# A change to a kernel

A Trainium2 kernel in Tile. Each change is traced through the code before it is run; then its result is given, and at the end why.

## The inputs

From the reference program:

~~~python
D_MODEL = 1024
BATCH = 1
SEQ = 1024
DEPTH = 2
N_EVEN = (DEPTH + 1) // 2
N_ODD = DEPTH // 2
SSD_HEADS = 16
SSD_HEAD_DIM = 64
SSD_INNER = SSD_HEADS * SSD_HEAD_DIM
SSD_GROUPS = 4
SSD_STATE = 128
SSD_CONV = 4
SSD_CONV_PAD = (2, 1)
SSD_CHUNK = 128
SSD_XBC = SSD_INNER + 2 * SSD_GROUPS * SSD_STATE
SC_WIDTH = 1024
SC_CONV = 3
MLA_HEADS = 8
MLA_Q_RANK = 256
MLA_KV_RANK = 128
MLA_NOPE = 64
MLA_ROPE = 32
MLA_V = 64
MLA_WIDTH = MLA_HEADS * MLA_V
ROPE_THETA = 10000.0
ATTN_BLOCK = 128
ATTN_SCALE = (MLA_NOPE + MLA_ROPE) ** -0.5
POOL_WINDOWS = (2, 4, 8, 16)
POOL_GROUP = 128
POOL_WIDTH = POOL_GROUP * len(POOL_WINDOWS)
EPS = 1e-5
ALPHA = (2 * DEPTH) ** 0.25
BETA = (8 * DEPTH) ** -0.25
EVEN_SIZES = (SSD_INNER, SSD_XBC, 2 * SSD_HEADS, SC_WIDTH, SC_WIDTH, SC_WIDTH, SC_WIDTH)
ODD_SIZES = (MLA_Q_RANK, MLA_KV_RANK, MLA_ROPE, MLA_WIDTH, POOL_WIDTH, POOL_WIDTH)
EVEN_PROJ = sum(EVEN_SIZES)
ODD_PROJ = sum(ODD_SIZES)
EVEN_OUT = SSD_INNER + SC_WIDTH
~~~

The reference program's inputs, by name, type and shape:

~~~text
x: float32 [1, 1024, 1024]
positions: int32 [1, 1024]
ev_w_in: float32 [1, 1024, 7200]
ev_conv_w: float32 [1, 4, 2048]
ev_conv_b: float32 [1, 2048]
ev_a_log: float32 [1, 2, 16]
ev_dt_bias: float32 [1, 2, 16]
ev_d_skip: float32 [1, 2, 16]
ev_norm_g: float32 [1, 1024]
ev_sc_conv_w: float32 [1, 3, 1024]
ev_w_out: float32 [1, 2048, 1024]
ev_ln_g: float32 [1, 1024]
ev_ln_b: float32 [1, 1024]
od_w_in: float32 [1, 1024, 1952]
od_q_norm_g: float32 [1, 256]
od_w_uq: float32 [1, 256, 768]
od_kv_norm_g: float32 [1, 128]
od_w_ukv: float32 [1, 128, 1024]
od_pool_w: float32 [1, 4, 128, 128]
od_pool_scale: float32 [1, 512]
od_w_out: float32 [1, 1024, 1024]
od_ln_g: float32 [1, 1024]
od_ln_b: float32 [1, 1024]
~~~

## The kernel

This version passes the check below. Parts that the changes do not touch are left out, as marked.

~~~python
from contextlib import ExitStack
import numpy as np
import concourse.bass as bass
import concourse.tile as tile
from concourse import mybir
from concourse._compat import with_exitstack
F32 = mybir.dt.float32
F32R = mybir.dt.float32r
I32 = mybir.dt.int32
AF = mybir.ActivationFunctionType
ALU = mybir.AluOpType
AX = mybir.AxisListType
PSUM = bass.MemoryType.PSUM
DRAM = bass.MemoryType.DRAM
P = 128
S = 1024
D = 1024
KD = D // P
HALF = 512
NB = S // P
G = 4
# ... lines 22 to 27 left out
def col_range(key):
    kd = key[0]
    if kd == "X":
        return 1024 + 128 * key[1]
    if kd == "B":
        return 2048 + 128 * key[1]
    if kd == "C":
        return 2560 + 128 * key[1]
    if kd == "br":
        return 3104 + 1024 * key[1] + 128 * key[2]
    raise KeyError(key)
def wtile(inputs, key):
    kd = key[0]
    w0 = np.asarray(inputs["ev_w_in"])[0]
    if kd == "Z":
        t = w0[512 * key[2]:512 * key[2] + 512, 256 * key[1]:256 * key[1] + 256]
        return t.reshape(4, P, 256).transpose(1, 0, 2).reshape(P, 1024)
    if kd == "O":
        return np.asarray(inputs["ev_w_out"])[0][128 * key[1]:128 * key[1] + 128]
    if kd == "I":
        t = np.asarray(inputs["od_w_in"])[0][:, key[1]:key[1] + 128]
    else:
        c = col_range(key)
# ... lines 51 to 63 stand in the diff
    def tile_steps(key):
        return [("fm", key, kk) for kk in range(KD)]
    def to_front(keys):
        n = 0
        while n < len(queue) and queue[n][2] != 0:
            n += 1
        queue[n:n] = [s for key in keys for s in tile_steps(key)]
    def pull(n):
        for _ in range(min(n, len(queue))):
            ops.append(queue.pop(0))
    for key in (("B", 0), ("C", 0), ("X", 0), ("X", 1)):
        queue += tile_steps(key)
# ... lines 76 to 82 stand in the diff
        ops.append(("z0", g))
        pull(FB)
        for c in range(NB):
            ops.append(("p2", g, c))
            ops.append(("z", g, c))
            pull(F2)
            if (g, c) == ROPE_AT:
                ops.append(("rope",))
            if c > 0:
                ops.append(("p2s", g, c - 1))
# ... lines 93 to 117 stand in the diff
    for op in main_plan():
        if op[0] == "z0":
            seq += [("Z", op[1], 0), ("Z", op[1], 1)]
        elif op[0] == "fm" and op[2] == 0:
            seq.append(op[1])
    seq += [("O", kk) for h in range(2) for kk in range(2 * KD)]
    seq += [("I", c) for c in ODD_ORDER]
# ... lines 125 to 131 stand in the diff
def pack(inputs):
    f = lambda n: np.asarray(inputs[n])
    x = f("x")[0]
    w = f("ev_w_in")[0]
    w1 = f("od_w_in")[0]
    tiles = [wtile(inputs, key) for key in weight_index()]
    vec = np.zeros((P, V_N), x.dtype)
    cw = f("ev_conv_w")[0]
    vec[:, V_CONVW:V_CONVW + 64] = cw.reshape(4, 16, P).transpose(2, 1, 0).reshape(P, 64)
    vec[:, V_CONVB:V_CONVB + 16] = f("ev_conv_b")[0].reshape(16, P).T
    vec[:, V_SCW:V_SCW + 24] = f("ev_sc_conv_w")[0].reshape(3, 8, P).transpose(2, 1, 0).reshape(P, 24)
    vec[:, V_NG:V_NG + 8] = f("ev_norm_g")[0].reshape(8, P).T
    vec[:, V_QG:V_QG + 2] = f("od_q_norm_g")[0].reshape(2, P).T
    vec[:, V_KVG:V_KVG + 1] = f("od_kv_norm_g")[0].reshape(1, P).T
    vec[:, V_PS:V_PS + 4] = f("od_pool_scale")[0].reshape(4, P).T
    vec[:32, V_DTB] = f("ev_dt_bias")[0].reshape(32)
    c = np.ascontiguousarray
    ident = np.eye(P, dtype=np.float32)
    up = np.triu(np.ones((P, P), np.float32))
    sgn = up - up.T
    consts = np.concatenate([ident, up, up.T, sgn, ident + np.float32(1)], axis=1)
    inv = np.zeros((4, 16), np.float32)
    for gi, win in enumerate(POOL_W):
        for e in range(16):
            pos = e if e < 8 else S - 16 + e
            lo, hi = max(pos - win // 2, 0), min(pos + win - win // 2, S)
# ... lines 158 to 163 left out
        "wt": c(np.stack(tiles)),
# ... lines 165 to 180 left out
def fl(ap):
    return ap.rearrange("p a b -> p (a b)")
def bc_last(ap, n):
    s = list(ap.shape)
    return ap.unsqueeze(len(s)).broadcast_to(s + [n])
def bc_mid(ap, axis, n):
    s = list(ap.shape)
    return ap.unsqueeze(axis).broadcast_to(s[:axis] + [n] + s[axis:])
class Weights:
# ... lines 190 to 199 stand in the diff
            self.raw[i] = raw
# ... lines 201 to 207 stand in the diff
            hi = self.pool.tile([P, 1024], F32R, name="whi", tag="whi", bufs=3)
            lo = self.pool.tile([P, 1024], F32R, name="wlo", tag="wlo", bufs=3)
            nc.scalar.copy(out=hi, in_=raw)
            nc.vector.tensor_tensor(out=lo, in0=raw, in1=hi.bitcast(F32), op=ALU.subtract)
# ... lines 212 to 217 stand in the diff
        self.split(i + 1 + self.ahead)
        self.used += 1
        return self.out.pop(i)
class K:
    pass
def setup(k):
    nc, tc, ctx, a = k.nc, k.tc, k.ctx, k.a
    k.const = ctx.enter_context(tc.tile_pool(name="const", bufs=1))
    k.big = ctx.enter_context(tc.tile_pool(name="big", bufs=8))
    k.dram = ctx.enter_context(tc.tile_pool(name="dr", bufs=1, space=DRAM))
    cs = k.const.tile([P, 640], F32, name="consts")
    k.ident, k.up, k.lo, k.sgn, k.onei = (cs[:, 128 * i:128 * i + 128] for i in range(5))
    k.vec = k.const.tile([P, V_N], F32, name="vec")
    def load_consts():
        nc.sync.dma_start(out=k.vec, in_=a["vec"])
# ... lines 233 to 236 left out
    k.ssq = k.const.tile([P, NB, G], F32, name="ssq")
    k.pa = ctx.enter_context(tc.tile_pool(name="psa", bufs=2, space=PSUM))
    k.pb = ctx.enter_context(tc.tile_pool(name="psb", bufs=4, space=PSUM))
def big(k, name):
    return k.big.tile([P, 4096], F32R, name=name, tag="big")
def view(t, n):
    return t.rearrange("p (a b) -> p a b", a=n)
# ... lines 244 to 252 left out
def rope_tables(k, tmp):
    nc, a = k.nc, k.a
    V = nc.vector
# ... lines 256 to 262 left out
    V.tensor_copy(out=posf, in_=posi)
    rest = t("ang")
    V.tensor_tensor(out=view(rest, NB), in0=bc_last(posf, 16), in1=bc_mid(invf, 1, NB), op=ALU.mult)
# ... lines 266 to 268 left out
    acc = t("racc")
    def turns(nn, v):
        V.tensor_scalar(out=nn, in0=v, scalar1=float(1.0 / two_pi), scalar2=mag, op0=ALU.mult, op1=ALU.add)
        V.tensor_scalar(out=nn, in0=nn, scalar1=mag, scalar2=None, op0=ALU.subtract)
    nn = t("rnn")
    for i, sh in enumerate((18, 6, None)):
# ... lines 275 to 289 left out
        V.scalar_tensor_tensor(out=ph, in0=nn, scalar=-P1, in1=ph, op0=ALU.mult, op1=ALU.add)
# ... lines 291 to 302 left out
        V.scalar_tensor_tensor(out=acc, in0=nn, scalar=-pc, in1=acc, op0=ALU.mult, op1=ALU.add)
    lim = 3.1415925
    V.tensor_scalar(out=acc, in0=acc, scalar1=lim, scalar2=-lim, op0=ALU.min, op1=ALU.max)
    V.scalar_tensor_tensor(out=nn, in0=acc, scalar=-1.0, in1=acc, op0=ALU.mult, op1=ALU.max)
    V.tensor_scalar(out=nn, in0=nn, scalar1=-1.0, scalar2=float(np.float32(np.pi / 2)), op0=ALU.mult, op1=ALU.add)
    nc.scalar.activation(out=k.sin2[:, :, 16:32], in_=view(acc, NB), func=AF.Sin)
    nc.scalar.activation(out=k.cos2[:, :, 0:16], in_=view(nn, NB), func=AF.Sin)
    V.tensor_copy(out=k.cos2[:, :, 16:32], in_=k.cos2[:, :, 0:16])
    V.tensor_scalar(out=k.sin2[:, :, 0:16], in0=k.sin2[:, :, 16:32], scalar1=-1.0, scalar2=None, op0=ALU.mult)
def mm3(nc, out, shi, slo, mhi, mlo, start, stop):
    nc.tensor.matmul(out, shi, mhi, start=start, stop=False)
    nc.tensor.matmul(out, shi, mlo, start=False, stop=False)
    nc.tensor.matmul(out, slo, mhi, start=False, stop=stop)
def mm6(nc, outs, shi, slo, mhis, mlos, start, stop):
    for out, mhi, mlo in zip(outs, mhis, mlos):
        nc.tensor.matmul(out, shi, mhi, start=start, stop=False)
        nc.tensor.matmul(out, shi, mlo, start=False, stop=False)
    for out, mhi in zip(outs, mhis):
        nc.tensor.matmul(out, slo, mhi, start=False, stop=stop)
def halves(t):
    return [t[:, 0:HALF], t[:, HALF:2 * HALF]]
# ... lines 324 to 328 left out
def dt_chain(k, tp, dtT):
    nc, a, sp = k.nc, k.a, k.dts_pool
    V = nc.vector
# ... lines 332 to 336 left out
    V.tensor_tensor(out=k.dsum, in0=dsk[:, 0:16], in1=dsk[:, 16:32], op=ALU.add)
# ... lines 338 to 343 left out
    X, e, s, s2, p = t("dx"), t("de"), t("dsv"), t("ds2"), t("dp")
    pv = view(pt, NB)
    nc.scalar.copy(out=view(X, NB), in_=pv[:, :, 0:32])
    V.tensor_tensor(out=view(X, NB), in0=pv[:, :, 32:64], in1=view(X, NB), op=ALU.add)
    V.scalar_tensor_tensor(out=e, in0=X, scalar=-1.0, in1=X, op0=ALU.mult, op1=ALU.max)
    nc.scalar.activation(out=e, in_=e, func=AF.Exp, scale=-1.0)
    V.tensor_scalar(out=s, in0=e, scalar1=2.0, scalar2=None, op0=ALU.add)
    V.reciprocal(out=s, in_=s)
    V.tensor_tensor(out=s, in0=s, in1=e, op=ALU.mult)
    V.tensor_tensor(out=s2, in0=s, in1=s, op=ALU.mult)
    V.tensor_scalar(out=p, in0=s2, scalar1=1.0 / 17.0, scalar2=None, op0=ALU.mult)
    for j in range(7, 0, -1):
        V.scalar_tensor_tensor(out=p, in0=p, scalar=1.0 / (2 * j + 1), in1=s2, op0=ALU.add, op1=ALU.mult)
    V.scalar_tensor_tensor(out=p, in0=p, scalar=1.0, in1=s, op0=ALU.add, op1=ALU.mult)
    V.tensor_scalar(out=X, in0=X, scalar1=0.0, scalar2=None, op0=ALU.max)
    dt = t("dt")
    V.scalar_tensor_tensor(out=dt, in0=p, scalar=2.0, in1=X, op0=ALU.mult, op1=ALU.add)
    da = t("da")
    V.scalar_tensor_tensor(out=view(da, NB), in0=view(dt, NB), scalar=-1.0, in1=bc_mid(aexp, 1, NB), op0=ALU.mult, op1=ALU.mult)
# ... lines 363 to 376 left out
    nc.scalar.copy(out=k.cs, in_=cp[:, 0:256])
# ... lines 378 to 380 left out
    V.tensor_tensor(out=dec, in0=cp[:, 256:512], in1=k.cs, op=ALU.subtract)
    nc.scalar.activation(out=dec, in_=dec, func=AF.Exp)
    V.tensor_scalar(out=dt, in0=dt, scalar1=0.25, scalar2=None, op0=ALU.mult)
    V.tensor_tensor(out=k.dw, in0=dec, in1=dt, op=ALU.mult)
    dtv = view(dt, NB)
    V.tensor_scalar(out=dt, in0=dt, scalar1=0.5, scalar2=None, op0=ALU.mult)
    V.tensor_tensor(out=k.dtb, in0=dtv[:, :, 0:16], in1=dtv[:, :, 16:32], op=ALU.add)
    V.tensor_tensor(out=k.dtd, in0=dtv[:, :, 0:16], in1=dtv[:, :, 16:32], op=ALU.subtract)
    k.crow = k.dram.tile([NB, 2, 16 * P], F32, name="crow")
    rowT = big(k, "rowT").bitcast(F32)[:32, 0:NB * P].rearrange("p (c l) -> p c l", c=NB)
    for q in range(2):
        rp = k.pb.tile([P, 512], F32, name="rps", tag="pb")
        for c in range(4):
            nc.tensor.transpose(out=rp[:32, P * c:P * c + P], in_=k.cs[:, 32 * (4 * q + c):32 * (4 * q + c) + 32], identity=k.ident)
        nc.scalar.copy(out=fl(rowT[:, 4 * q:4 * q + 4]), in_=rp[:32])
    nc.sync.dma_start(out=k.crow.rearrange("c d (h l) -> (d h) c l", l=P), in_=rowT)
def split(nc, hi, lo, src, lo_eng, scale=None):
    if scale is None:
        nc.scalar.copy(out=hi, in_=src)
        lo_eng.tensor_tensor(out=lo, in0=src, in1=hi.bitcast(F32), op=ALU.subtract)
    else:
        nc.scalar.mul(out=hi, in_=src, mul=scale)
        nc.vector.scalar_tensor_tensor(out=lo, in0=src, scalar=scale, in1=hi.bitcast(F32), op0=ALU.mult, op1=ALU.subtract)
def layer0_main(k):
    nc, tc, a = k.nc, k.tc, k.a
    V, A, GP, PE = nc.vector, nc.scalar, nc.gpsimd, nc.tensor
    W = k.W
# ... lines 408 to 434 stand in the diff
            W.load(1)
# ... lines 436 to 445 stand in the diff
    k.sin2 = k.const.tile([P, NB, 32], F32, name="sin2")
    tp = cs4 = dw4 = ecs4 = et4 = None
    def op_dt():
        nonlocal tp, cs4, dw4, ecs4, et4
        dt_finish()
        dctx.close()
# ... lines 452 to 458 stand in the diff
        return cvp.tile([P, 512], F32, name=name, tag="cv", bufs=CVB)
    def t1(name, dt=F32):
        return tp.tile([P, 256], dt, name=name, tag="t1", bufs=4)
    groups = [dict() for _ in range(G)]
    def conv_half(ps, idx, dst, h):
        w = lambda j: k.vec[:, V_CONVW + 4 * idx + j:V_CONVW + 4 * idx + j + 1]
        lo = HALF * h
        acc = cv("cacc")
        A.activation(out=acc, in_=ps[:, lo:lo + HALF], func=AF.Identity, bias=k.vec[:, V_CONVB + idx:V_CONVB + idx + 1], scale=w(2))
        for j, sh in ((1, -1), (0, -2), (3, 1)):
            a0 = -sh if h == 0 and sh < 0 else 0
            a1 = HALF - sh if h == 1 and sh > 0 else HALF
            V.scalar_tensor_tensor(out=acc[:, a0:a1], in0=ps[:, lo + a0 + sh:lo + a1 + sh], scalar=w(j), in1=acc[:, a0:a1], op0=ALU.mult, op1=ALU.add)
        th = cv("cth")
        A.activation(out=th, in_=acc, func=AF.Tanh, scale=0.5)
        if dst is None:
            dst = acc
# ... lines 476 to 481 stand in the diff
            g, j = key[1] // 2, key[1] % 2
            st = groups[g]
            if j == 0 and "xfm" not in st:
                st["xfm"] = view(big(k, "xfm").bitcast(F32), 4)
            for h in range(2):
                conv_half(ps, key[1], st["xfm"][:, j, HALF * h:HALF * h + HALF], h)
        elif kd in ("B", "C"):
            g, q = key[1], "BC".index(kd)
            st = groups[g]
            if "xfm" not in st:
                st["xfm"] = view(big(k, "xfm").bitcast(F32), 4)
            if "bc" not in st:
# ... lines 494 to 500 stand in the diff
            hs = [slice(0, HALF), slice(HALF, S)]
            if q == 1:
                br["u"] = t4("bru")
                A.copy(out=br["u"], in_=ps)
# ... lines 505 to 521 stand in the diff
            else:
                for h in range(2):
                    th = cv("brt")
                    A.activation(out=th, in_=ps[:, hs[h]], func=AF.Tanh, scale=0.5)
                    V.scalar_tensor_tensor(out=th, in0=th, scalar=1.0, in1=ps[:, hs[h]], op0=ALU.add, op1=ALU.mult)
                    acc = br["a"][h]
                    GP.tensor_tensor(out=acc, in0=acc, in1=th, op=ALU.mult)
                    nc.sync.dma_start(out=k.ybd[j, :, hs[h]], in_=acc)
    live = {}
    def op_fm(key, kk):
        if kk == 0:
# ... lines 533 to 539 stand in the diff
    def op_z0(g):
        st = groups[g]
        st["zw"] = (W.get(("Z", g, 0)), W.get(("Z", g, 1)))
        zx = big(k, "zx").bitcast(F32)
        st["zs"], st["xtm"] = view(zx[:, 0:2048], NB), view(zx[:, 2048:4096], NB)
        st["hin"] = view(big(k, "hin").bitcast(F32), NB)
    def op_z(g, c):
        st = groups[g]
        h, o = c // 4, (c % 4) * P
# ... lines 549 to 555 stand in the diff
    def s_cols(c):
        return slice(256 if c == NB - 1 else 0, 256 if c == 0 else 512)
    def h_cols(c):
        return slice(256 if c == 0 else 0, 256 if c == NB - 1 else 512)
    def dirs(cols):
        return slice(cols.start // 256, cols.stop // 256)
    def op_p2(g, c):
        st = groups[g]
        g4 = slice(4 * g, 4 * g + 4)
        hin = st["hin"]
        ps = k.pb.tile([P, 512], F32, name="xps", tag="pb")
        for j in range(3):
            PE.transpose(out=ps[:, P * j:P * j + P], in_=st["xfm"][:, j, P * c:P * c + P], identity=k.ident)
        A.copy(out=st["xtm"][:, c, :], in_=ps[:, 0:256])
        bhl = t1("bhl", F32R)
        bh, bl = bhl[:, 0:P], bhl[:, P:256]
        split(nc, bh, bl, ps[:, 256:384], V)
        xd = t2("xd")
# ... lines 574 to 576 left out
        V.tensor_tensor(out=xd.rearrange("p (q h d) -> p q h d", q=2, h=HPG)[:, d], in0=bc_mid(xv, 1, d.stop - d.start), in1=bc_last(dw4[:, c, d, g4], HD), op=ALU.mult)
# ... lines 578 to 580 left out
    def op_p2s(g, c):
        st = groups[g]
# ... lines 583 to 595 left out
    def op_p2b(g):
        st = groups[g]
# ... lines 598 to 603 left out
    def op_p3f(g, c):
        st = groups[g]
        g4 = slice(4 * g, 4 * g + 4)
        blk = slice(P * c, P * c + P)
# ... lines 608 to 612 left out
        hs = slice(512 * g, 512 * g + 512)
# ... lines 614 to 616 left out
        for h in range(HPG):
            hh = 4 * g + h
            sl = slice(P * h, P * h + P)
# ... lines 620 to 622 left out
        V.tensor_tensor(out=E, in0=E, in1=tb, op=ALU.max)
        A.activation(out=E, in_=E, func=AF.Exp, scale=-1.0)
        V.tensor_tensor(out=E, in0=E, in1=Dm, op=ALU.mult)
        cb = tb[:, P:256]
        A.copy(out=cb, in_=cbp[:, P:256])
        V.tensor_tensor(out=cb, in0=cbp[:, 0:P], in1=cb, op=ALU.add)
        V.tensor_tensor(out=cb, in0=cb, in1=k.onei, op=ALU.mult)
        V.tensor_tensor(out=view(E, HPG), in0=view(E, HPG), in1=bc_mid(cb, 1, HPG), op=ALU.mult)
# ... lines 631 to 633 left out
    def op_p3x(g, c):
        st = groups[g]
# ... lines 636 to 639 left out
        xs = t2("xs", F32R)
# ... lines 641 to 644 left out
    def op_p3b(g, c):
        st = groups[g]
        f = st.pop(("f", c))
        g4 = slice(4 * g, 4 * g + 4)
        blk = slice(P * c, P * c + P)
# ... lines 650 to 656 left out
        V.tensor_tensor(out=tov, in0=yov, in1=bc_last(ecs4[:, c, d, g4], HD), op=ALU.mult)
        yd = k.pb.tile([P, 512], F32, name="yd", tag="pb")
        for h in range(HPG):
            sl = slice(P * h, P * h + P)
            PE.matmul(yd[:, sl], f["Mh"][:, sl], f["xs"][:, h].rearrange("p q d -> p (q d)"), start=True, stop=False)
            PE.matmul(yd[:, P * h:P * h + HD], f["Ml"][:, sl], f["xs"][:, h, 0, :], start=False, stop=True)
        ta = t1("ta")
        GP.tensor_tensor(out=view(ta, HPG), in0=view(st["xtm"][:, c, :], HPG), in1=bc_last(k.dsum[:, g4], HD), op=ALU.mult)
        for q in range(d.start, d.stop):
            GP.tensor_tensor(out=ta, in0=to[:, 256 * q:256 * q + 256], in1=ta, op=ALU.add)
        ydv = yd.rearrange("p (h q d) -> p h q d", h=HPG, q=2)
        V.tensor_tensor(out=view(ta, HPG), in0=ydv[:, :, 0, :], in1=view(ta, HPG), op=ALU.add)
        V.tensor_tensor(out=view(ta, HPG), in0=ydv[:, :, 1, :], in1=view(ta, HPG), op=ALU.add)
        yg = t1("yg")
        GP.tensor_tensor(out=yg, in0=ta, in1=st["zs"][:, c, :], op=ALU.mult)
        A.activation(out=ta, in_=yg, func=AF.Square, accum_out=k.ssq[:, c, g:g + 1])
        nc.sync.dma_start(out=k.yad[c, :, 256 * g:256 * g + 256], in_=yg)
    def op_end():
        r = k.const.tile([P, NB], F32, name="rinv")
        V.tensor_reduce(out=r, in_=k.ssq, axis=AX.X, op=ALU.add)
        V.tensor_scalar(out=r, in0=r, scalar1=1.0 / (16 * 1024), scalar2=EPS, op0=ALU.mult, op1=ALU.add)
# ... lines 678 to 701 stand in the diff
        k.nc.vector.scalar_tensor_tensor(out=xr[:, sl], in0=xr[:, sl], scalar=ALPHA, in1=ps[n], op0=ALU.mult, op1=ALU.add)
def row_stats(k, pool, xr, ps=None):
    nc = k.nc
    V = nc.vector
    st6 = pool.tile([P, 2, 6], F32, name="st6", tag="st6", bufs=2)
    for n in range(2):
        sl = slice(HALF * n, HALF * n + HALF)
        if ps is not None:
            V.scalar_tensor_tensor(out=xr[:, sl], in0=xr[:, sl], scalar=ALPHA, in1=ps[n], op0=ALU.mult, op1=ALU.add)
        V.bn_stats(out=st6[:, n, :], in_=xr[:, sl])
    mv = pool.tile([P, 2], F32, name="mv", tag="mv", bufs=2)
    V.bn_aggr(out=mv, in_=st6)
    rs = pool.tile([P, 1], F32, name="rs", tag="rs", bufs=2)
    V.tensor_scalar(out=rs, in0=mv[:, 1:2], scalar1=EPS, scalar2=None, op0=ALU.add)
    nc.gpsimd.tensor_tensor(out=rs, in0=rs, in1=k.neghalf, op=ALU.pow)
    return mv[:, 0:1], rs
def outproj0(k):
    nc, tc, a = k.nc, k.tc, k.a
    V, A, GP, PE = nc.vector, nc.scalar, nc.gpsimd, nc.tensor
    W = k.W
    octx = ExitStack()
    pool = octx.enter_context(tc.tile_pool(name="op0", bufs=1))
# ... lines 724 to 737 stand in the diff
        nm = pool.tile([P, 1], F32, name="nm0", tag="nm0", bufs=2)
        V.tensor_scalar(out=nm, in0=mean, scalar1=-1.0, scalar2=None, op0=ALU.mult)
        A.activation(out=xr, in_=xr, func=AF.Identity, bias=nm)
        A.mul(out=xr, in_=xr, mul=rs)
        GP.tensor_tensor(out=xr, in0=xr, in1=lng, op=ALU.mult)
        GP.tensor_tensor(out=xr, in0=xr, in1=lnb, op=ALU.add)
        nc.sync.dma_start(out=k.x1d[c], in_=xr)
    def ln_t(c, xn):
        h, o = c // 4, (c % 4) * P
        if k.x1hi[h] is None:
            k.x1hi[h] = view(big(k, f"x1hi{h}"), KD)
            k.x1lo[h] = view(big(k, f"x1lo{h}"), KD)
        ps = k.pa.tile([P, 1024], F32, name="lnt2", tag="pa")
        for f in range(KD):
            PE.transpose(out=ps[:, P * f:P * f + P], in_=xn[:, P * f:P * f + P], identity=k.ident)
        split(nc, k.x1hi[h][:, :, o:o + P], k.x1lo[h][:, :, o:o + P], view(ps, KD), V)
    rows = {}
    for h in range(2):
        ps = []
        for c in range(4):
            if c < 2:
                t = k.pa.tile([P, 1024], F32, name="ops", tag="pa")
                ps.append([t[:, 0:HALF], t[:, HALF:D]])
# ... lines 761 to 769 stand in the diff
                gemm(kk, c, w)
            if h == 0 and kk in YB_AT:
                yb_load(YB_AT.index(kk))
            with tc.issue_after(W.last):
                if h == 0 and kk == KD + 3:
                    nc.sync.dma_start(out=lng, in_=a["ln"][0:1, :].partition_broadcast(P))
                    nc.sync.dma_start(out=lnb, in_=a["ln"][1:2, :].partition_broadcast(P))
                if kk in X_AT:
                    c = 4 * h + X_AT.index(kk)
                    rows[c] = t4("h0")
                    nc.sync.dma_start(out=rows[c], in_=a["x"][c])
            if h == 1 and kk == KD:
                tok = layer1_in(k)
        w = [W.get(("O", kk)) for kk in (2 * KD - 2, 2 * KD - 1)]
# ... lines 784 to 791 left out
    layer1_fm(k, tok, lambda c: ln_t(c, rows[c]), octx.close)
def layer1_in(k):
    nc, tc, a = k.nc, k.tc, k.a
    V, A, GP, PE = nc.vector, nc.scalar, nc.gpsimd, nc.tensor
    W = k.W
# ... lines 797 to 799 left out
    for q in range(4):
        raw = W.pool.tile([P, 1024], F32, name="w1raw", tag="wraw", bufs=RAWB)
# ... lines 802 to 805 left out
    st = {}
# ... lines 807 to 811 left out
        ps = k.pb.tile([P, 512], F32, name="tps", tag="pb")
        for kk in range(KD):
            mm3(nc, ps[:, 0:416], k.x1hi[h][:, kk, o:o + P], k.x1lo[h][:, kk, o:o + P], w1h[:, kk, :], w1l[:, kk, :], kk == 0, kk == KD - 1)
        ss = pool.tile([P, 2], F32, name="ss2", tag="ss2", bufs=2)
        A.activation(out=k.qkt[:, c, 0:256], in_=ps[:, 0:256], func=AF.Square, accum_out=ss[:, 0:1])
        A.activation(out=k.qkt[:, c, 256:384], in_=ps[:, 256:384], func=AF.Square, accum_out=ss[:, 1:2])
        V.tensor_scalar(out=ss[:, 0:1], in0=ss[:, 0:1], scalar1=1.0 / 256, scalar2=EPS, op0=ALU.mult, op1=ALU.add)
        V.tensor_scalar(out=ss[:, 1:2], in0=ss[:, 1:2], scalar1=1.0 / 128, scalar2=EPS, op0=ALU.mult, op1=ALU.add)
        GP.tensor_tensor(out=ss, in0=ss, in1=k.neghalf.broadcast_to([P, 2]), op=ALU.pow)
        V.tensor_scalar(out=k.qkt[:, c, 0:256], in0=ps[:, 0:256], scalar1=ss[:, 0:1], scalar2=None, op0=ALU.mult)
        V.tensor_scalar(out=k.qkt[:, c, 256:384], in0=ps[:, 256:384], scalar1=ss[:, 1:2], scalar2=None, op0=ALU.mult)
        m1 = pool.tile([P, 2, 32], F32, name="m1", tag="m1", bufs=2)
        V.tensor_tensor(out=m1[:, 0, :], in0=ps[:, 384:416], in1=k.cos2[:, c, :], op=ALU.mult)
        V.tensor_tensor(out=m1[:, 1, 0:16], in0=ps[:, 400:416], in1=k.sin2[:, c, 0:16], op=ALU.mult)
        V.tensor_tensor(out=m1[:, 1, 16:32], in0=ps[:, 384:400], in1=k.sin2[:, c, 16:32], op=ALU.mult)
        V.tensor_tensor(out=k.krt[:, c, :], in0=m1[:, 0, :], in1=m1[:, 1, :], op=ALU.add)
    return tok
def layer1_fm(k, tok, ln_t, close0):
    nc, tc, a = k.nc, k.tc, k.a
    V, A, GP, PE = nc.vector, nc.scalar, nc.gpsimd, nc.tensor
    W = k.W
    wts, parts_ps = {}, {}
    tiles = [("I", c) for c in ODD_ORDER]
    def mmh(i, h):
        if i not in wts:
            wts[i] = W.get(tiles[i])
        whi, wlo = wts[i]
        wh, wl = view(whi, KD), view(wlo, KD)
        ps = k.pb.tile([P, 512], F32, name="fps", tag="pb")
        for kk in range(KD):
# ... lines 842 to 864 left out
    UP = S + 16
    ups, gds, pool_in = {}, {}, {}
    def evac(i, h):
        ps = parts_ps.pop((i, h))
        sl = slice(HALF * h, HALF * h + HALF)
# ... lines 870 to 884 left out
        A.activation(out=dst, in_=ps, func=AF.Tanh, scale=0.5)
        V.scalar_tensor_tensor(out=dst, in0=dst, scalar=1.0, in1=ps, op0=ALU.add, op1=ALU.mult)
    def pool_chain(gi):
        u = ups[gi]
        cur, lo, hi = u, 0, UP
        sh = 1
        nlev = gi + 1
        for lev in range(nlev):
# ... lines 893 to 900 left out
            cur, lo, hi = nx, nlo, nhi
# ... lines 902 to 910 left out
    def pool_mm(gi):
        ph, pl = pool_in.pop(gi)
        for h in range(2):
            sl = slice(HALF * h, HALF * h + HALF)
# ... lines 915 to 935 left out
def layer1_wu(k):
    nc, tc, a = k.nc, k.tc, k.a
    GP = nc.gpsimd
# ... lines 939 to 945 left out
    for q in range(2):
        raw = k.W.pool.tile([P, 1024], F32, name="uqraw", tag="wraw", bufs=RAWB)
        nc.sync.dma_start(out=raw[:, 0:768], in_=a["wuq"][:, q, :])
        split(nc, uqh[:, q, :], uql[:, q, :], raw[:, 0:768], GP)
    raw = k.W.pool.tile([P, 1024], F32, name="ukraw", tag="wraw", bufs=RAWB)
# ... lines 951 to 956 left out
def layer1_up(k, pool, wu, krope, knope):
    nc = k.nc
    V, A, PE = nc.vector, nc.scalar, nc.tensor
# ... lines 960 to 1013 left out
def attention(k):
    nc, tc, a = k.nc, k.tc, k.a
    V, A, GP, PE = nc.vector, nc.scalar, nc.gpsimd, nc.tensor
# ... lines 1017 to 1023 left out
    def krope(h):
# ... lines 1025 to 1027 left out
        sl = slice(HALF * h, HALF * h + HALF)
# ... lines 1029 to 1031 left out
    def prep(hd):
        qT = pool.tile([96, 2, S], F32R, name="qT", tag="qT", bufs=2)
        for h in range(2):
            sl = slice(HALF * h, HALF * h + HALF)
# ... lines 1036 to 1040 left out
    def knope(hd):
        for h in range(2):
            sl = slice(HALF * h, HALF * h + HALF)
# ... lines 1044 to 1049 left out
    def scores(hd, i):
        qT, kt = qTs[hd], kT[hd % 3]
        ps = k.pa.tile([P, 1024], F32, name="sps", tag="pa")
        blk = slice(P * i, P * i + P)
        for h in range(2):
            sl = slice(HALF * h, HALF * h + HALF)
# ... lines 1056 to 1137 left out
class OutProj1:
# ... lines 1139 to 1146 left out
    def load(self):
        k = self.k
        sq = self.next.pop(0)
        raw = self.pool.tile([P, D], F32, name="woraw", tag="woraw", bufs=WOB)
        k.nc.sync.dma_start(out=raw, in_=k.a["wo1"][:, 4 * sq[0] + sq[1], :])
        self.raws.append((sq, raw))
    def split(self):
        k = self.k
        (s, q), raw = self.raws.pop(0)
        if s not in self.wo:
            self.wo[s] = [view(big(k, f"wo{s}{x}"), 4) for x in "hl"]
        h, l = self.wo[s]
        split(k.nc, h[:, q, :], l[:, q, :], raw, k.nc.gpsimd if s == 1 and q % 2 < WOG else k.nc.vector)
    def part(self, c, s):
        k, nc = self.k, self.k.nc
        blk = slice(P * c, P * c + P)
        y = self.pool.tile([P, 2, 4, P], F32R, name="yhl", tag="yhl", bufs=2)
        src = k.yd if s == 1 else k.zs
# ... lines 1165 to 1172 left out
        wh, wl = self.wo[s]
# ... lines 1174 to 1177 left out
    def run(self, out):
        k, nc, tc, a = self.k, self.k.nc, self.k.tc, self.k.a
        V, GP = nc.vector, nc.gpsimd
        with tc.tile_pool(name="op1", bufs=1) as pool:
# ... lines 1182 to 1190 left out
            for c in range(NB):
                blk = slice(P * c, P * c + P)
# ... lines 1193 to 1198 left out
                hs = [slice(0, HALF), slice(HALF, D)]
# ... lines 1200 to 1206 left out
def build(ctx, tc, a, out):
# ... lines 1208 to 1211 left out
    k.W = Weights(k, k.wctx.enter_context(tc.tile_pool(name="w0", bufs=2)))
# ... lines 1213 to 1221 left out
def kernel(**inputs):
# ... lines 1223 to 1227 left out
    for name in NAMES:
        arr = np.ascontiguousarray(arrays[name])
        feeds[f"in_{name}_dram"] = arr
        args.append(nc.dram_tensor(f"in_{name}_dram", arr.shape, mybir.dt.from_np(arr.dtype), kind="ExternalInput").ap())
    args.append(nc.dram_tensor("out_0_dram", (S, D), F32, kind="ExternalOutput").ap())
# ... lines 1233 to 1236 left out
~~~

## The check

Each version is built for the chip and then run in the instruction-level simulator with its race detector on. The run must end, and the outputs must be finite and agree with the reference within bounds. A version can fail by a data race, a semaphore race, a deadlock, NaN or inf, wrong values, a read of memory that it has not written, or a refusal by the build. The simulator fills memory that was never written with NaN and refuses most reads of bytes that still belong to an earlier tile. Tile gives a tile its slot at its first write; tiles of one tag take their slots in the order in which the code first writes them, while other ready work may be reordered; a deadlock over slots is found when the kernel is built.

## Change 1, to the kernel above

~~~diff
--- before.py
+++ after.py
@@ -51,13 +51,14 @@
         t = w0[:, c:c + 128]
     return t.reshape(KD, P, P).transpose(1, 0, 2).reshape(P, 1024)
 BR_ORDER = (1, 2, 0, 3)
-F2, F3, FB, FT, FC = 0, 7, 6, 4, 4
+F2, F3, FB, FC = 0, 4, 6, 6
+J0 = 3
 ROPE_AT = (2, 2)
 L1_ORDER = "t0 l2 t1 l3 t2 l4 t3 l5 m0 l6 m1 l7".split()
-YB_AT = (0, 1, 3, 4, 6, 7, 9, 10)
+YB_AT = (0, 1, 2, 3, 4, 5, 6, 7)
 X_AT = (10, 11, 12, 13)
 WOB, WOI, WOG, PI, NV, LA = 2, 3, 1, 1, 0, 2
-T4B, T2B, CVB, RAWB = 1, 10, 3, 2
+T4B, T2B, CVB, RAWB = 1, 10, 3, 4
 def main_plan():
     ops = []
     queue = []
@@ -76,7 +77,7 @@
     pull(8)
     ops.append(("dt",))
     pull(len(queue))
-    for j in range(8):
+    for j in range(J0):
         for q in BR_ORDER:
             queue += tile_steps(("br", q, j))
     for g in range(G):
@@ -93,25 +94,45 @@
         ops.append(("p2s", g, NB - 1))
         ops.append(("p2b", g))
         if g + 1 < G:
-            to_front([("X", 2 * g + 2), ("X", 2 * g + 3)])
+            to_front([("X", 2 * g + 2), ("X", 2 * g + 3), ("B", g + 1), ("C", g + 1)])
         ops.append(("p3f", g, 0))
         pull(FC)
         for c in range(NB):
             ops.append(("p3x", g, c))
             if c + 1 < NB:
                 ops.append(("p3f", g, c + 1))
+            if g == G - 1 and c == 2:
+                ops.append(("tp", 0))
+            if g == G - 1 and c == NB - 1:
+                ops.append(("tp", 1))
             pull(F3)
             ops.append(("p3b", g, c))
-        if g + 1 < G:
-            to_front([("B", g + 1), ("C", g + 1)])
-            while any(s[1][0] in ("B", "C", "X") for s in queue):
-                pull(1)
+        while any(s[1][0] in ("B", "C", "X") for s in queue):
+            pull(1)
     ops.append(("end",))
-    for c in range(NB):
-        pull(FT)
+    ops.append(("tp", 2))
+    pull(4)
+    ops.append(("tp", 3))
+    pull(4)
+    ops += [("sw", 0, i) for i in range(SW_N)]
+    pull(len(queue))
+    ops.append(("sw", 1, 0))
+    for n in range(NP):
+        for i in range(7):
+            ops.append(("sp", n, i))
+            if n + 1 < NP and 0 < i + 1 < SW_N:
+                ops.append(("sw", n + 1, i + 1))
+        if n + 2 < NP:
+            ops.append(("sw", n + 2, 0))
+        if n in YA_P:
+            ops.append(("ya", YA_P.index(n)))
+    for c in range(len(YA_P), NB):
         ops.append(("ya", c))
-    pull(len(queue))
     return ops
+SW_N = 6
+YA_P = (1, 2)
+PAIRS = [p for j in range(J0, 8) for p in ((("br", 1, j), ("br", 2, j)), (("br", 3, j), ("br", 0, j)))]
+NP = len(PAIRS)
 ODD_ORDER = [c for j in range(4) for c in (928 + 128 * j, 1440 + 128 * j)] + [416 + 128 * j for j in range(4)]
 def weight_seq():
     seq = []
@@ -125,7 +146,7 @@
     return seq
 def weight_index():
     idx = {}
-    for key in weight_seq():
+    for key in weight_seq() + [key for p in PAIRS for key in p]:
         idx.setdefault(key, len(idx))
     return idx
 V_CONVW, V_CONVB, V_SCW, V_NG, V_QG, V_KVG, V_PS, V_DTB, V_N = 0, 64, 80, 104, 112, 114, 115, 119, 120
@@ -190,10 +211,11 @@
     def __init__(self, k, pool, ahead=1):
         self.k, self.pool, self.ahead = k, pool, ahead
         self.seq, self.idx = weight_seq(), weight_index()
+        self.limit = self.seq.index(("O", 0))
         self.loaded = self.done = self.used = 0
         self.raw, self.out = {}, {}
     def load(self, upto):
-        while self.loaded < min(upto, len(self.seq)):
+        while self.loaded < min(upto, self.limit):
             i = self.loaded
             raw = self.pool.tile([P, 1024], F32, name="wraw", tag="wraw", bufs=RAWB)
             self.last = self.k.nc.sync.dma_start(out=raw, in_=self.k.a["wt"][self.idx[self.seq[i]]]).ins
@@ -201,7 +223,7 @@
             self.loaded += 1
     def split(self, upto):
         nc = self.k.nc
-        while self.done < min(upto, len(self.seq)):
+        while self.done < min(upto, self.limit):
             i = self.done
             self.load(i + 1)
             raw = self.raw.pop(i)
@@ -212,6 +234,9 @@
             self.out[i] = (hi, lo)
             self.done += 1
             self.load(i + 2)
+    def release(self):
+        self.limit = len(self.seq)
+        self.split(self.used + 1 + self.ahead)
     def get(self, key):
         i = self.used
         assert self.seq[i] == key, (self.seq[i], key)
@@ -408,27 +433,29 @@
     k.x1d = k.dram.tile([NB, P, D], F32, name="x1d")
     k.yad = k.dram.tile([NB, P, D], F32, name="yad")
     k.ybd = k.dram.tile([NB, P, S], F32, name="ybd")
-    sctx = ExitStack()
+    bctx, sctx = ExitStack(), ExitStack()
+    cvp = bctx.enter_context(tc.tile_pool(name="cvp", bufs=1))
     k.dts_pool = sctx.enter_context(tc.tile_pool(name="dts", bufs=1))
-    cvp = sctx.enter_context(tc.tile_pool(name="cvp", bufs=1))
     dctx = ExitStack()
     dtp = dctx.enter_context(tc.tile_pool(name="dtt", bufs=1))
     wdt = dtp.tile([P, 256], F32, name="dtraw")
     nc.sync.dma_start(out=wdt, in_=a["wdt"].rearrange("p k f -> p (k f)"))
-    xhi = [view(big(k, f"xhi{h}"), KD) for h in range(2)]
-    xlo = [view(big(k, f"xlo{h}"), KD) for h in range(2)]
+    xs = [[big(k, f"x{h}{q}").rearrange("p (s a t) -> p s a t", s=2, a=4) for q in range(2)] for h in range(2)]
+    def xhl(h, kk):
+        t = xs[h][kk // 4]
+        return t[:, 0, kk % 4, :], t[:, 1, kk % 4, :]
     whl = dtp.tile([P, KD, 64], F32R, name="dthl")
     split(nc, whl[:, :, 0:32], whl[:, :, 32:64], view(wdt, KD), V)
     ps = k.pa.tile([P, 1024], F32, name="dtg", tag="pa")
     for kk in range(KD):
-        raw = dtp.tile([P, 2, HALF], F32, name="xraw", tag="xraw", bufs=4)
+        raw = view(W.pool.tile([P, 1024], F32, name="xraw", tag="wraw", bufs=RAWB), 2)
         if kk == 0:
             for h in range(2):
                 nc.sync.dma_start(out=raw[:, h, :], in_=a["xT"][h, :, kk, :])
         else:
             nc.sync.dma_start(out=raw, in_=a["xT"][:, :, kk, :].rearrange("h p t -> p h t"))
         for h in range(2):
-            split(nc, xhi[h][:, kk, :], xlo[h][:, kk, :], raw[:, h, :], V)
+            split(nc, *xhl(h, kk), raw[:, h, :], V)
         if kk == 1:
             k.load_consts()
         if kk == 5:
@@ -436,10 +463,10 @@
         for h in range(2):
             sl = slice(HALF * h, HALF * h + HALF)
             if kk > 0:
-                PE.matmul(ps[:32, sl], whl[:, kk, 0:32], xlo[h][:, kk, :], start=False, stop=False)
-            PE.matmul(ps[:64, sl], whl[:, kk, :], xhi[h][:, kk, :], start=kk == 0, stop=kk == KD - 1)
+                PE.matmul(ps[:32, sl], whl[:, kk, 0:32], xhl(h, kk)[1], start=False, stop=False)
+            PE.matmul(ps[:64, sl], whl[:, kk, :], xhl(h, kk)[0], start=kk == 0, stop=kk == KD - 1)
             if kk == 0:
-                PE.matmul(ps[:32, sl], whl[:, kk, 0:32], xlo[h][:, kk, :], start=False, stop=False)
+                PE.matmul(ps[:32, sl], whl[:, kk, 0:32], xhl(h, kk)[1], start=False, stop=False)
     W.split(1)
     dt_finish = dt_path(k, dtp, ps)
     k.cos2 = k.const.tile([P, NB, 32], F32, name="cos2")
@@ -452,7 +479,7 @@
         tp = sctx.enter_context(tc.tile_pool(name="ssdt", bufs=1))
         cs4, dw4, ecs4, et4 = (t.rearrange("p (c d h) -> p c d h", c=NB, d=2) for t in (k.cs, k.dw, k.ecs, k.etot))
     def t4(name):
-        return tp.tile([P, S], F32, name=name, tag="t4", bufs=T4B)
+        return cvp.tile([P, S], F32, name=name, tag="t4", bufs=T4B)
     def t2(name, dt=F32):
         return tp.tile([P, 512], dt, name=name, tag="t2", bufs=T2B)
     def cv(name):
@@ -476,6 +503,19 @@
         V.scalar_tensor_tensor(out=dst, in0=th, scalar=1.0, in1=acc, op0=ALU.add, op1=ALU.mult)
         return dst
     br = {}
+    def br_conv(u, j):
+        hs = [slice(0, HALF), slice(HALF, S)]
+        w = lambda i: k.vec[:, V_SCW + 3 * j + i:V_SCW + 3 * j + i + 1]
+        br["a"] = []
+        for h in range(2):
+            acc = cvp.tile([P, 512], F32, name="bra", tag="bra", bufs=2)
+            A.mul(out=acc, in_=u[:, hs[h]], mul=w(1))
+            for i, sh in ((0, -1), (2, 1)):
+                a0 = 1 if h == 0 and sh < 0 else 0
+                a1 = HALF - 1 if h == 1 and sh > 0 else HALF
+                lo = HALF * h + sh
+                V.scalar_tensor_tensor(out=acc[:, a0:a1], in0=u[:, lo + a0:lo + a1], scalar=w(i), in1=acc[:, a0:a1], op0=ALU.mult, op1=ALU.add)
+            br["a"].append(acc)
     def fm_finish(key, ps):
         kd = key[0]
         if kd == "X":
@@ -494,7 +534,7 @@
                 st["bc"] = view(big(k, "bc"), 4)
             for h in range(2):
                 sl = slice(HALF * h, HALF * h + HALF)
-                v = conv_half(ps, 8 + 4 * q + g, st["xfm"][:, 2, sl] if q == 0 else None, h)
+                v = conv_half(ps, 8 + 4 * q + g, st["xfm"][:, 2 + q, sl], h)
                 split(nc, st["bc"][:, 2 * q, sl], st["bc"][:, 2 * q + 1, sl], v, V)
         else:
             q, j = key[1], key[2]
@@ -505,17 +545,7 @@
             elif q == 2:
                 u = br["u"]
                 V.tensor_tensor(out=u, in0=ps, in1=u, op=ALU.mult)
-                w = lambda i: k.vec[:, V_SCW + 3 * j + i:V_SCW + 3 * j + i + 1]
-                br["a"] = []
-                for h in range(2):
-                    acc = tp.tile([P, 512], F32, name="bra", tag="bra", bufs=2)
-                    A.mul(out=acc, in_=u[:, hs[h]], mul=w(1))
-                    for i, sh in ((0, -1), (2, 1)):
-                        a0 = 1 if h == 0 and sh < 0 else 0
-                        a1 = HALF - 1 if h == 1 and sh > 0 else HALF
-                        lo = HALF * h + sh
-                        V.scalar_tensor_tensor(out=acc[:, a0:a1], in0=u[:, lo + a0:lo + a1], scalar=w(i), in1=acc[:, a0:a1], op0=ALU.mult, op1=ALU.add)
-                    br["a"].append(acc)
+                br_conv(u, j)
             elif q == 0:
                 for h in range(2):
                     V.tensor_tensor(out=br["a"][h], in0=ps[:, hs[h]], in1=br["a"][h], op=ALU.mult)
@@ -533,7 +563,7 @@
             live[key] = (W.get(key), k.pa.tile([P, 1024], F32, name="gps", tag="pa"))
         (whi, wlo), ps = live[key]
         wh, wl = view(whi, KD), view(wlo, KD)
-        mm6(nc, halves(ps), wh[:, kk, :], wl[:, kk, :], [t[:, kk, :] for t in xhi], [t[:, kk, :] for t in xlo], kk == 0, kk == KD - 1)
+        mm6(nc, halves(ps), wh[:, kk, :], wl[:, kk, :], *zip(*(xhl(h, kk) for h in range(2))), kk == 0, kk == KD - 1)
         if kk == KD - 1:
             del live[key]
             fm_finish(key, ps)
@@ -549,7 +579,7 @@
         ps = k.pb.tile([P, 512], F32, name="zps", tag="pb")[:, 0:256]
         for kk in range(KD):
             wh, wl = st["zw"][kk // 4]
-            mm3(nc, ps, xhi[h][:, kk, o:o + P], xlo[h][:, kk, o:o + P], view(wh, 4)[:, kk % 4, :], view(wl, 4)[:, kk % 4, :], kk == 0, kk == KD - 1)
+            mm3(nc, ps, *(t[:, o:o + P] for t in xhl(h, kk)), view(wh, 4)[:, kk % 4, :], view(wl, 4)[:, kk % 4, :], kk == 0, kk == KD - 1)
         zt = t1("zt")
         A.activation(out=zt, in_=ps, func=AF.Tanh, scale=0.5)
         V.scalar_tensor_tensor(out=st["zs"][:, c, :], in0=zt, scalar=1.0, in1=ps, op0=ALU.add, op1=ALU.mult)
@@ -678,24 +708,142 @@
         GP.tensor_tensor(out=r, in0=r, in1=k.neghalf.broadcast_to([P, NB]), op=ALU.pow)
         V.tensor_scalar(out=r, in0=r, scalar1=0.25, scalar2=None, op0=ALU.mult)
         k.rinv = r
-        k.ahi = [view(big(k, f"ahi{h}"), KD) for h in range(2)]
-        k.alo = [view(big(k, f"alo{h}"), KD) for h in range(2)]
+        sctx.close()
+        k.w2 = bctx.enter_context(tc.tile_pool(name="w2", bufs=1))
+    T = {}
+    def op_tp(kk):
+        ra, rb = (W.pool.tile([P, 1024], F32, name="xtraw", tag="wraw", bufs=RAWB) for _ in range(2))
+        for r, q in ((ra, kk), (rb, kk + 4)):
+            nc.sync.dma_start(out=view(r, 2), in_=a["xT"][:, :, q, :].rearrange("h p t -> p h t"))
+        a0, a1, b0, b1 = ra[:, 0:HALF], ra[:, HALF:S], rb[:, 0:HALF], rb[:, HALF:S]
+        for o, p, q in ((a0, a1, a0), (a1, b1, a1), (b1, b1, a0), (b0, b0, b1)):
+            V.tensor_tensor(out=o, in0=p, in1=q, op=ALU.subtract)
+        t = big(k, "xT4").rearrange("p (s a t) -> p s a t", s=2, a=4)
+        for i, r in ((0, ra), (2, rb)):
+            split(nc, t[:, 0, i:i + 2, :], t[:, 1, i:i + 2, :], view(r, 2), V)
+        T[kk] = t
+    sp = [dict() for _ in PAIRS]
+    def op_sw(n, i):
+        st = sp[n]
+        if i == 0:
+            st["r"] = []
+            for key in PAIRS[n]:
+                r = W.pool.tile([P, 1024], F32, name="sraw", tag="wraw", bufs=RAWB)
+                nc.sync.dma_start(out=r, in_=a["wt"][W.idx[key]])
+                st["r"].append(r)
+            return
+        r1, r2 = st["r"]
+        h1, h2 = halves(r1), halves(r2)
+        def wsplit(pool, tags, r):
+            hi, lo = (pool.tile([P, 1024], F32R, name=t, tag=t, bufs=b) for t, b in tags)
+            split(nc, hi, lo, r, V)
+            return list(zip(halves(hi), halves(lo)))
+        if i == 1:
+            st["L11"], st["L12"] = wsplit(W.pool, (("whi", 3), ("wlo", 3)), r1)
+        elif i == 2:
+            t = k.w2.tile([P, HALF], F32, name="s3t", tag="s3t", bufs=1)
+            GP.tensor_tensor(out=t, in0=h1[0], in1=h2[0], op=ALU.subtract)
+            s3 = k.w2.tile([P, 2, HALF], F32R, name="s3", tag="s3", bufs=2)
+            split(nc, s3[:, 0], s3[:, 1], t, V)
+            st["S3"] = (s3[:, 0], s3[:, 1])
+        elif i == 3:
+            GP.tensor_tensor(out=h2[0], in0=h2[0], in1=h2[1], op=ALU.add)
+            st["S1"], st["L22"] = wsplit(W.pool, (("whi", 3), ("wlo", 3)), r2)
+        elif i == 4:
+            V.tensor_tensor(out=h1[0], in0=h2[0], in1=h1[0], op=ALU.subtract)
+            V.tensor_tensor(out=h1[1], in0=h1[1], in1=h1[0], op=ALU.subtract)
+        else:
+            st["S2"], st["S4"] = wsplit(k.w2, (("b4h", 2), ("b4l", 2)), r1)
+    def snap(ps):
+        t = k.w2.tile([P, HALF], F32, name="snap", tag="snap", bufs=3)
+        A.copy(out=t, in_=ps)
+        return t
+    def comb(out, ps, t):
+        V.tensor_tensor(out=out, in0=ps, in1=t, op=ALU.add)
+    def silu2(h, src):
+        th = cv("brt")
+        A.activation(out=th, in_=src, func=AF.Tanh, scale=0.5)
+        V.scalar_tensor_tensor(out=th, in0=th, scalar=1.0, in1=src, op0=ALU.add, op1=ALU.mult)
+        br["th", h] = th
+    def gate(h, j):
+        acc = br["a"][h]
+        GP.tensor_tensor(out=acc, in0=acc, in1=br.pop(("th", h)), op=ALU.mult)
+        nc.sync.dma_start(out=k.ybd[j, :, HALF * h:HALF * h + HALF], in_=acc)
+    PRODS = (("L11", 0, "A"), ("L12", 1, "B"), ("S2", "T2", "A"), ("S3", "T3", "D"), ("S1", "T1", "A"), ("L22", "T4", "D"), ("S4", 3, "A"))
+    TI = {"T1": 0, "T3": 1, "T4": 2, "T2": 3}
+    def op_sp(n, i):
+        st = sp[n]
+        left, right, bank = PRODS[i]
+        if bank not in st:
+            st[bank] = k.pb.tile([P, 512], F32, name="s" + bank, tag="pb")
+            fresh = True
+        else:
+            fresh = False
+        ps = st[bank]
+        wh, wl = (view(t, 4) for t in st.pop(left))
+        for kk in range(4):
+            if right in TI:
+                mh, ml = T[kk][:, 0, TI[right], :], T[kk][:, 1, TI[right], :]
+            else:
+                mh, ml = xhl(right // 2, 4 * (right % 2) + kk)
+            for m, (s_, x_) in enumerate(((wh, mh), (wh, ml), (wl, mh))):
+                PE.matmul(ps, s_[:, kk, :], x_, start=fresh and kk == 0 and m == 0, stop=kk == 3 and m == 2, skip_group_check=True)
+        first, j = PAIRS[n][0][1] == 1, PAIRS[n][0][2]
+        lo, hi = slice(0, HALF), slice(HALF, S)
+        if i == 0:
+            st["p1"] = snap(ps)
+            if first:
+                br["u"] = t4("bru")
+        elif i == 1:
+            c = br["u"][:, lo] if first else cv("c11")
+            comb(c, ps, st.pop("p1"))
+            if not first:
+                silu2(0, c)
+        elif i == 2:
+            st["v"] = snap(ps)
+        elif i == 3:
+            st["d7"] = snap(ps)
+        elif i == 4:
+            if first:
+                comb(br["u"][:, hi], ps, st.pop("d7"))
+            else:
+                c = cv("c22")
+                comb(c, ps, st.pop("d7"))
+                GP.tensor_tensor(out=br["a"][1], in0=c, in1=br["a"][1], op=ALU.mult)
+        elif i == 5:
+            c = cv("c21")
+            comb(c, ps, st.pop("v"))
+            if first:
+                GP.tensor_tensor(out=br["u"][:, lo], in0=c, in1=br["u"][:, lo], op=ALU.mult)
+            else:
+                GP.tensor_tensor(out=br["a"][0], in0=c, in1=br["a"][0], op=ALU.mult)
+                gate(0, j)
+        elif first:
+            V.tensor_tensor(out=br["u"][:, hi], in0=ps, in1=br["u"][:, hi], op=ALU.mult)
+            br_conv(br["u"], j)
+        else:
+            silu2(1, ps)
+            gate(1, j)
+        if n == NP - 1 and i == 0:
+            W.release()
+    k.ay = {}
     def op_ya(c):
-        h, o = c // 4, (c % 4) * P
-        for q in range(2):
-            y = t2("yab")
-            nc.sync.dma_start(out=y, in_=k.yad[c, :, HALF * q:HALF * q + HALF])
-            V.tensor_scalar(out=y, in0=y, scalar1=k.rinv[:, c:c + 1], scalar2=None, op0=ALU.mult)
-            ps = k.pb.tile([P, 512], F32, name="yat", tag="pb")
-            for f in range(4):
-                PE.transpose(out=ps[:, P * f:P * f + P], in_=y[:, P * f:P * f + P], identity=k.ident)
-            t = cv("yas")
-            V.tensor_tensor(out=view(t, 4), in0=view(ps, 4), in1=bc_last(k.vec[:, V_NG + 4 * q:V_NG + 4 * q + 4], P), op=ALU.mult)
-            split(nc, k.ahi[h][:, 4 * q:4 * q + 4, o:o + P], k.alo[h][:, 4 * q:4 * q + 4, o:o + P], view(t, 4), V)
-    table = {"fm": op_fm, "z0": op_z0, "z": op_z, "p2": op_p2, "p2s": op_p2s, "p2b": op_p2b, "p3f": op_p3f, "p3x": op_p3x, "p3b": op_p3b, "dt": op_dt, "rope": lambda: rope_tables(k, t2), "end": op_end, "ya": op_ya}
+        if c // 2 not in k.ay:
+            k.ay[c // 2] = big(k, f"ay{c // 2}").rearrange("p (s a t) -> p s a t", s=2, a=KD)
+        o = (c % 2) * P
+        t = k.ay[c // 2]
+        y = W.pool.tile([P, S], F32, name="yab", tag="wraw", bufs=RAWB)
+        nc.sync.dma_start(out=y, in_=k.yad[c])
+        A.mul(out=y, in_=y, mul=k.rinv[:, c:c + 1])
+        ps = k.pa.tile([P, 1024], F32, name="yat", tag="pa")
+        for f in range(KD):
+            PE.transpose(out=ps[:, P * f:P * f + P], in_=y[:, P * f:P * f + P], identity=k.ident)
+        V.tensor_tensor(out=view(y, KD), in0=view(ps, KD), in1=bc_last(k.vec[:, V_NG:V_NG + KD], P), op=ALU.mult)
+        split(nc, t[:, 0, :, o:o + P], t[:, 1, :, o:o + P], view(y, KD), V)
+    table = {"fm": op_fm, "z0": op_z0, "z": op_z, "p2": op_p2, "p2s": op_p2s, "p2b": op_p2b, "p3f": op_p3f, "p3x": op_p3x, "p3b": op_p3b, "dt": op_dt, "rope": lambda: rope_tables(k, t2), "end": op_end, "ya": op_ya, "tp": op_tp, "sw": op_sw, "sp": op_sp}
     for op in main_plan():
         table[op[0]](*op[1:])
-    sctx.close()
+    bctx.close()
 def row_add(k, xr, ps):
     for n in range(2):
         sl = slice(HALF * n, HALF * n + HALF)
@@ -724,14 +872,21 @@
     lng = pool.tile([P, D], F32, name="lng")
     lnb = pool.tile([P, D], F32, name="lnb")
     t4 = lambda nm: pool.tile([P, D], F32, name=nm, tag="t4", bufs=8)
-    bhi = [view(big(k, f"bhi{h}"), KD) for h in range(2)]
-    blo = [view(big(k, f"blo{h}"), KD) for h in range(2)]
-    yh, yl = (k.ahi, bhi), (k.alo, blo)
+    by = {}
+    def yhl(kk, c):
+        if kk < KD:
+            t, o = k.ay[c // 2], (c % 2) * P
+            return t[:, 0, kk, o:o + P], t[:, 1, kk, o:o + P]
+        t, o = by[c // 4, (kk - KD) // 4], (c % 4) * P
+        return t[:, 0, kk % 4, o:o + P], t[:, 1, kk % 4, o:o + P]
     def yb_load(j):
         raw = W.pool.tile([P, D], F32, name="ybr", tag="wraw", bufs=RAWB)
         nc.sync.dma_start(out=raw, in_=k.ybd[j])
         for h in range(2):
-            split(nc, bhi[h][:, j, :], blo[h][:, j, :], raw[:, HALF * h:HALF * h + HALF], V, scale=0.5)
+            if (h, j // 4) not in by:
+                by[h, j // 4] = big(k, f"by{h}{j // 4}").rearrange("p (s a t) -> p s a t", s=2, a=4)
+            t = by[h, j // 4]
+            split(nc, t[:, 0, j % 4, :], t[:, 1, j % 4, :], raw[:, HALF * h:HALF * h + HALF], V, scale=0.5)
     k.x1hi, k.x1lo = [None, None], [None, None]
     def ln_rows(c, xr):
         mean, rs = row_stats(k, pool, xr)
@@ -761,9 +916,7 @@
             else:
                 ps.append([k.pb.tile([P, 512], F32, name="ops", tag="pb") for _ in range(2)])
         def gemm(kk, c, w):
-            yhh, yll = yh[kk // KD][h], yl[kk // KD][h]
-            blk = slice(P * c, P * c + P)
-            mm6(nc, ps[c], yhh[:, kk % KD, blk], yll[:, kk % KD, blk], halves(w[0]), halves(w[1]), kk == 0, kk == 2 * KD - 1)
+            mm6(nc, ps[c], *yhl(kk, 4 * h + c), halves(w[0]), halves(w[1]), kk == 0, kk == 2 * KD - 1)
         for kk in range(2 * KD - 2):
             w = W.get(("O", kk))
             for c in range(4):
~~~

### Trace

1. Diff in order.
 - Constants: F3 7→4, FC 4→6, `J0 = 3`, YB_AT, RAWB 2→4.
 - Plan: only 12 br tiles stay direct. B/C of g+1 move ahead of p3. New ops are tp, sw, sp, and ya moves.
 - `weight_index` gains the PAIRS keys. Weights gets `limit` and `release`.
 - cvp moves to bctx. xhi/xlo become four `xs` big tiles. xraw moves to tag wraw; t4 and bra move to cvp.
 - `br_conv` is factored out, and C now uses `xfm[:, 3]`.
 - op_end closes sctx and opens w2. New bodies: op_tp, op_sw, op_sp, op_ya.
 - outproj0: the ay/by layouts, `yhl`, `yb_load` and gemm.

2. Layout. `xs[h][kk//4]` is [P,2,4,512], 4096 elements. Writer `split(nc, *xhl(h, kk), ...)` and all readers use the same helper. For kk=5, h=1 this is x11, index 1. `*zip(*(xhl(h, kk) ...))` yields (hi0,hi1),(lo0,lo1), which are mm6's mhis and mlos. The indices agree.

3. Are the seven products right? Let A11,A12 = halves of r1 and A21,A22 = halves of r2. B11,B12 are the low-kk token halves and B21,B22 the high-kk ones.
 - op_tp in order: a0=B12-B11 (T1), a1=B22-B12 (T3), b1=B22-T1 (T2), b0=B21-T2, minus the usual T4. Stored order is a0,a1,b0,b1 = 0,1,2,3, matching `TI`.
 - op_sw: S3=A11-A21 is taken at i=2, before h2[0] becomes S1=A21+A22 at i=3. Then h1[0]=S1-A11 (S2) and h1[1]=A12-S2 (S4). L11/L12 were split at i=1, before r1 changes.
 - Bank A: P1, +S2T2, +S1T1, +S4B22. Bank D: S3T3, +A22(B21-T2).
 - C11=B+p1. C22=A after i=4 plus d7. C21=D plus v. C12=A at the end. These are the Winograd identities with the sign absorbed.

4. Use of the results. First pair (q=1, q=2): u_lo=C11, u_hi=C22, then u_lo*=C21 and u_hi*=C12, followed by `br_conv`. Second pair (q=3, q=0): silu of C11 and C12, a *= C21 and C22. Each half receives all its factors before `gate`. The missing 0.5 is still supplied by `scale=0.5` in yb_load.

5. PSUM bits. Bank A gets start=True only when `fresh and kk == 0 and m == 0`; later products use start=False after a stop=True. The Trainium skill's PSUM page says last_mm has no observable effect and that a synchronised mid-group read is allowed. snap reads are tracked against the next matmul. Each of A, B, D is its own 2 KiB pb tile, so no other start clears its bits. Four slots: B is freed at i=1, so the next pair's A and B find room.

6. Plan counts. br steps: 96.
 - g0: FB leaves 90. to_front inserts 32 after the 2 steps that end the tile. FC takes 2 br and 4 X. The 32 p3 pulls take 28 X/B/C and 4 br, leaving 84.
 - g1 ends at 72 and g2 at 60. g3: 54, 48, then 16 after p3.
 - tp2, 4, tp3, 4 leave 8, exactly one tile not yet obtained.

7. whi slots (3). At g1's z0 a br tile is half used (4 steps left), with Z0 and Z1 live, and the get of Z1 splits a fourth tile. Cycle? That split needs the br tile's last four steps, later in code. They need only xs, the already split weights and an open pa tile. They are ready work, so the slot frees. At sw 0 the last fm tile holds one slot and the pair takes two. In steady state, sw(n+1,3) follows sp(n,2) while the L tile ended at sp(n,1). Release at n=9, i=0: O0 takes the third slot, O1 waits for sp(9,1), already independent. No cycle.

8. big slots (8). Live: four xs, xfm, bc, zx, hin. B(g+1) finishes at c=4 of p3(g) and asks for a ninth tile, bc(g+1), while p3(g) still reads bc(g). Does anything p3(g) needs wait behind it? The conv result goes into `xfm[:, 2 + q]`, so acc, cth and the pa tile are released without bc(g+1). Only the two splits wait, and p3b(g,7) depends on neither. xfm(g+1) itself replaces xfm(g), last read by op_p2 as far as printed.

9. T tiles. T0 at g3 c=2 takes xfm(3)'s slot. T1 is written before p3b(3,7) in code but needs only hin's slot, last read in op_p3x(3,7), while it holds two of four wraw slots, none of which p3b uses. T2 and T3 take the remaining slots of bc, zx and hin. Then four xs plus four T fill all 8. ay0 at n=1? PRODS uses right 0, 1 and 3, never 2, so x10 is dead after the last fm. ay0 takes it, covering ya 0 and 1. ay1..3 come after pair 9.

10. wraw slots (4). Pair n+1 holds two until sw(n+1,5); sw(n+2,0) follows sp(n,6). ya adds one that drains into ay0. No blocked holder needs a later load. cv (3): brt0 is held from i=1 to i=5 with c22 and c21 passing through the other two. snap (3) holds at most v, d7 and the next p1.

11. Pools and names. After op_end, remaining br work uses cvp only (cv, bra, t4); t1 and t2 have no printed user left. cvp was entered before sctx, so closing order is nested. w2 exists before sw. `xs` inside op_p3x is local. PAIRS is defined before weight_index runs. W.limit is ("O", 0), equal to `used` after the last fm.

12. Operand rules. GP ops take c, u, a and raw halves, all SBUF. V ops have one PSUM input each. Matmul operands are F32R tiles written by split.

13. outproj. ay: [2,8,256], column (c%2)*128. by keyed (c//4,(kk-8)//4). yb_load j comes at kk=j, read at kk=8+j. Four ay and four by fill 8 slots; the h=0 ones free after its GEMM, as many as before.

14. Space. wraw grows 8192 bytes. Old printed SSD-phase sum: big 131072, W 32768, const at least 5216, cv/t4/bra 14336, t2+t1 24576, giving 207968 before dts. New: 216160 plus dts, about 5 KiB. The pair phase: 131072+40960+5216+14336+w2 32768=224352. The active size is 229376; the skill's scratch would leave 212992, but the passing version with its dts tiles already seems to stand at or above that. The limit in force and the left-out const, outproj and layer1 allocations are unseen, so the sum cannot be completed.

15. Weighing: algebra, order and slots close. The riskiest new access is bc(g+1) during p3(g), closed by the `st["xfm"][:, 2 + q, sl]` destination. Space is the main remaining doubt. The forecast is a pass.

Verdict before the run: it passes the check (chance of passing: 72 in 100).

### Result

The version passed the check. It also gave the right result on a Trainium2 chip.

## Why change 1 passed

A near version deadlocked:

~~~text
DeadlockException: Deadlock detected!
Tile yat_7757 (needed by I-7758, InstMatmult from kernel.py::841) is waiting for a slot of tag 'pa' of pool 'psa' (bufs=2); all of that tag's slots are held by ops_7431, ops_7432.
Tile wraw_7915 (needed by I-7916, InstDMACopy from kernel.py::222) is waiting for a slot of tag 'wraw' (without tag= or offset=, a tile's tag is its name) of pool 'w0' (bufs=4); all of that tag's slots are held by yab_7754, yab_7799, yab_7845, yab_7892.
If the tiles on a line above must be live at the same time, raise bufs= for their tag or give some of them another tag.
  line 1390, in kernel: with tile.TileContext(nc, schedule_with_timeline_sim=True) as tc:
~~~

From that version to this one:

~~~diff
--- before.py
+++ after.py
@@ -57,5 +57,4 @@
 L1_ORDER = "t0 l2 t1 l3 t2 l4 t3 l5 m0 l6 m1 l7".split()
 YB_AT = (0, 1, 2, 3, 4, 5, 6, 7)
-YA_O = (8, 9, 10, 11)
 X_AT = (10, 11, 12, 13)
 WOB, WOI, WOG, PI, NV, LA = 2, 3, 1, 1, 0, 2
@@ -128,5 +127,5 @@
         if n in YA_P:
             ops.append(("ya", YA_P.index(n)))
-    for c in range(len(YA_P), 4):
+    for c in range(len(YA_P), NB):
         ops.append(("ya", c))
     return ops
@@ -842,5 +841,4 @@
         V.tensor_tensor(out=view(y, KD), in0=view(ps, KD), in1=bc_last(k.vec[:, V_NG:V_NG + KD], P), op=ALU.mult)
         split(nc, t[:, 0, :, o:o + P], t[:, 1, :, o:o + P], view(y, KD), V)
-    k.op_ya = op_ya
     table = {"fm": op_fm, "z0": op_z0, "z": op_z, "p2": op_p2, "p2s": op_p2s, "p2b": op_p2b, "p3f": op_p3f, "p3x": op_p3x, "p3b": op_p3b, "dt": op_dt, "rope": lambda: rope_tables(k, t2), "end": op_end, "ya": op_ya, "tp": op_tp, "sw": op_sw, "sp": op_sp}
     for op in main_plan():
@@ -926,6 +924,4 @@
             if h == 0 and kk in YB_AT:
                 yb_load(YB_AT.index(kk))
-            if h == 0 and kk in YA_O:
-                k.op_ya(4 + YA_O.index(kk))
             with tc.issue_after(W.last):
                 if h == 0 and kk == KD + 3:
~~~

The riskiest place is `op_ya`. Each call writes a `yab` tile of tag `wraw` (four slots) and a `yat` tile of tag `pa` (two slots).

Here `for c in range(len(YA_P), NB):` puts chunks 2 to 7 after the last product, and chunks 0 and 1 run after pairs 1 and 2. The last direct `fm` tile is finished before that, so no long accumulation holds `pa`. Every `yat` comes before the first `ops` tile, and each call can drain its `yab`.

The near version stopped the plan at chunk 3 and called `k.op_ya(4 + YA_O.index(kk))` at kk 8 to 11, inside the output GEMM of h=0. There `ops` tiles for c=0 and c=1 hold both `pa` slots until the accumulation ends at kk=15. The message names that cycle: `yat_7757` waits for `pa`, held by `ops_7431` and `ops_7432`. Four undrained `yab` tiles hold all of `wraw`, so `wraw_7915`, likely the raw weight tile of a later step, gets no slot. The accumulators then cannot finish.

The rule comes from the code and the message: a tile that must drain during an accumulation cannot share a tag whose slots that accumulation all holds.

The trace in hindsight. The forecast was right, but no step decided the case on `pa`. Step 10 came nearest with "ya adds one that drains into ay0"; it did not ask whether `yat` gets a `pa` slot.

Step 8 is false in part: "B(g+1) finishes at c=4 of p3(g)". That holds for g=0 and g=2. For g=1 all six FC pulls are br steps, so B's last step, the 24th inserted, falls at c=5; its conclusion stands.

Step 14's sums recount correctly, with "dts, about 5 KiB" a guess. The pass settles the space doubt: the printed pair-phase tiles alone come to at least 224352 bytes, above the 212992 that the SBUF page calls usable with the DMA scratch reserved, so the build did not hold this kernel to that figure. Step 8 also rested on left-out lines for the last read of `xfm`.

To carry over. When a helper that takes a PSUM tile and a staging tile is moved into or out of an accumulation loop, list who holds every slot of both tags there, and whether those holders need the same staging tag to finish.
